# A change to a kernel

A Trainium2 kernel in raw Bass. Each change is traced through the code before it is run; then its result is given, and at the end why.

## The inputs

From the reference program:

~~~python
D_MODEL = 1024
BATCH = 1
SEQ = 256
DEPTH = 1
D_MIX = 2 * D_MODEL
EPS = 1e-6
NEG_INF = -1e30
ATT_WIDTH = D_MIX // 4
ATT_HEAD_DIM = 64
ATT_HEADS = ATT_WIDTH // ATT_HEAD_DIM
MOBA_BLOCK = 256
MOBA_TOPK = 3
MOBA_Q_CHUNK = 32
SSM_WIDTH = D_MIX // 2
SSM_HEAD_DIM = 64
SSM_HEADS = SSM_WIDTH // SSM_HEAD_DIM
SSM_GROUPS = 2
SSM_STATE = 128
SSM_CONV = 4
SSM_CHUNK = 128
SSM_CONV_DIM = SSM_WIDTH + 2 * SSM_GROUPS * SSM_STATE
MLSTM_WIDTH = D_MIX // 4
MLSTM_HEAD_DIM = 128
MLSTM_HEADS = MLSTM_WIDTH // MLSTM_HEAD_DIM
MLSTM_CONV = 4
MLSTM_CHUNK = 128
FFN_HIDDEN = 11 * D_MODEL // 4
FFN_CONV = 3
PROJ_SIZES = (ATT_WIDTH, ATT_WIDTH, ATT_WIDTH,
              SSM_WIDTH, SSM_CONV_DIM, SSM_HEADS,
              2 * MLSTM_WIDTH, MLSTM_WIDTH, MLSTM_WIDTH,
              MLSTM_HEADS, MLSTM_HEADS)
P_IN = sum(PROJ_SIZES)
kernel_name = "hybrid_moba_ssd_mlstm_convglu"
~~~

The reference program's inputs, by name, type and shape:

~~~text
x: float32 [1, 256, 1024]
norm1_w: float32 [1, 1024]
w_in: float32 [1, 1024, 6168]
q_norm_w: float32 [1, 64]
k_norm_w: float32 [1, 64]
ssm_conv_w: float32 [1, 4, 1536]
ssm_conv_b: float32 [1, 1536]
ssm_dt_bias: float32 [1, 16]
ssm_a_log: float32 [1, 16]
ssm_d: float32 [1, 16]
ssm_norm_w: float32 [1, 1024]
mlstm_conv_w: float32 [1, 4, 1024]
mlstm_conv_b: float32 [1, 1024]
mlstm_i_bias: float32 [1, 4]
mlstm_f_bias: float32 [1, 4]
mlstm_norm_w: float32 [1, 512]
w_out: float32 [1, 2048, 1024]
norm2_w: float32 [1, 1024]
ffn_w_up: float32 [1, 1024, 5632]
ffn_conv_w: float32 [1, 3, 2816]
ffn_conv_b: float32 [1, 2816]
ffn_w_down: float32 [1, 2816, 1024]
~~~

## The kernel

This version passes the check below. Parts that the changes do not touch are left out, as marked.

~~~python
from contextlib import ExitStack
import concourse.bass as bass
from concourse import mybir
F32 = mybir.dt.float32
F32R = mybir.dt.float32r
ACT = mybir.ActivationFunctionType
ALU = mybir.AluOpType
AX = mybir.AxisListType
P = 128
EPS = 1e-6
NEG = -1e30
def columns(D, SH):
    AW, SW = D // 2, D
    MW = D // 2
# ... lines 15 to 21 left out
    GC = 512
# ... lines 23 to 25 left out
def build(nc, A, out):
    _, T, D = A["x"].shape
    NT = T // P
    KD = D // P
    AW, DH = D // 2, 64
    AH = AW // DH
    SW = D
    SH, NG = SW // 64, 2
    MW = D // 2
    MH = MW // P
    FH = A["w_down"].shape[0] * 2
    FC = FH // P
    FJ = FC // 2
    GC = 512
# ... lines 40 to 42 left out
    assert (T, D, SH, AH, MH) == (256, 1024, 16, 8, 4) and FC % 2 == 0 and FJ % 2 == 1
    GROUPS, _, _ = columns(D, SH)
# ... lines 45 to 50 left out
    with ExitStack() as ctx:
        def sb(name, shape, dt=F32):
            return ctx.enter_context(nc.sbuf_tensor(name, shape, dt))
        def sem(name):
            return ctx.enter_context(nc.semaphore(name))
        x_pad = sb("x_pad", [P, NT, D + 1])
        x_sb = x_pad[:, :, 0:D]
        w_b = sb("w_b", [P, KD + NR * 2048])
        wraw = w_b[:, KD:].rearrange("p (r n) -> p r n", r=NR)
        n1 = w_b[:, 0:KD]
        whi = sb("whi", [P, NR, 2048], F32R)
        wlo = sb("wlo", [P, NR, 2048], F32R)
        hT = sb("hT", [P, KD, 2, T], F32R)
# ... lines 64 to 66 left out
        xn = sb("xn", [P, NT, D])
        yT = xn[:, :, :].rearrange("p a n -> p (a n)").rearrange("p (c t) -> p c t", c=KD)
        stat = sb("stat", [P, 40])
        par = sb("par", [P, P + 4 * FC + 2 + 4 + KD])
        ident = sb("ident", [P, P])
# ... lines 72 to 75 left out
        rdiag = sb("rdiag", [P, NT, P])
# ... lines 77 to 94 left out
        w24 = seg_b[:, 2 * P:2 * P + KD * 68].rearrange("p (k n) -> p k n", k=KD)
# ... lines 96 to 101 left out
        szT = sz_b[:, :].rearrange("p (c t) -> p c t", c=KD)
# ... lines 103 to 108 left out
        Cst = xw_b[:, 512:512 + MH * VA].rearrange("p (h e) -> p h e", h=MH)
        EL = xw_b[:, 0:1024].rearrange("p (c l) -> p c l", c=KD)
        Wm_b = sb("Wm_b", [P, NT * MH * VA])
        Wm = Wm_b[:, 0:1024].rearrange("p (h c t) -> p h c t", h=MH, c=NT)
        w24hi, w24lo = (m[:, :, :].rearrange("p c t -> p (c t)")[:, 0:KD * 68].rearrange("p (k n) -> p k n", k=KD)
                        for m in (mixT_hi, mixT_lo))
        nu = Wm_b[:, :].rearrange("p (c h e) -> p c h e", c=NT, h=MH)
        st_b = sb("st_b", [P, 1024])
        Sst = st_b[:, :].rearrange("p (g n) -> p g n", g=NG)
        sw = st_b[:, :].rearrange("p (c h t) -> p c h t", c=NT, h=MH)
        low = st_b[:, :].rearrange("p (h j t) -> p h j t", h=2, j=2)
        gv = mqkT[:, 0:4, :].rearrange("p (h j) t -> p h j t", h=2)
        cb_b = sb("cb_b", [P, 512])
        cbT = cb_b[:, :].rearrange("p (g c l) -> p g c l", g=NG, c=NT)
        glu = cb_b[:, :].rearrange("p (i t) -> p i t", i=2)
        btok = sb("btok", [P, NG, P])
        gT_hi = mixT_hi[:, 0:4, :].rearrange("p (a i) t -> p a i t", a=2)
        gT_lo = mixT_lo[:, 0:4, :].rearrange("p (a i) t -> p a i t", a=2)
        pj = [ctx.enter_context(nc.psum_tensor(f"pj{i}", [P, 1024], F32)) for i in range(2)]
# ... lines 128 to 134 stand in the diff
            return ap.rearrange("p (b h) e -> p b h e", b=2)[:, :, :, 0:P + 1]
        C_DT, C_LD, C_DTE = (0, 16), (32, 48), 80
        C_G, C_ENM, C_WI = (96, 100), (104, 108), 112
        _, p_n2, p_scw, p_scb, p_mcw, p_mcb, p_mn, p_sn = 0, 8, 16, 64, 76, 108, 116, 120
        p_fcw, p_fcb, p_qn = P, P + 3 * FC, P + 4 * FC
        p_b3 = p_qn + 2
# ... lines 141 to 147 stand in the diff
            seg_exp seg_masked mt_ready y_ps y_added
            kt_ps ktok_ready sc_ps sw_ready cst_ps cst_copied num0_ps nu_part int1_ps int1_done num1_ps
            h_ready mnorm_sq mnorm_ssq mnorm_rt ml_rows mlT_ps mlT_hi mlT_lo
            qk_sq qk_ms qk_rt qk_rows qkT_ps qk_normed s_ps p_masked p_exp p_scaled pT_ps pT_copied o_ps att_hi att_lo
            yg_ready yg_sq yg_sum yg_ssq yg_ms yg_rt yg_r ssmT_hi ssmT_lo x2_att x2_g0
            x2_ps x2_ready ssq2 ms2 rt2 r2_ready rdiag_ready rbc_ps rbc_ready h2_ps h2_hi h2_lo gscaled
            low_copied summed gbase gtap gconv gact gprod ghi glo tail_added last_ps res_ready out_done""".split()
        s = type("Signals", (), {name: sem(name) for name in names})
        wdma = [s.wdma0, s.wdma1, s.wdma2]
        w0_in = [s.w0_in0, s.w0_in1, s.w0_in2, s.w0_in2]
        ld_rows = nc.dram_tensor("ld_rows", [1, SH * T], F32)
        m_rows_d = nc.dram_tensor("m_rows_d", [1, MH * T], F32)
        block = ctx.enter_context(nc.Block())
        def in_unit(u):
            return A["w_in"][(u - 1) * P:u * P, :]
        def out_unit(i):
            return A["w_out"][i * P:(i + 1) * P, :]
        def up_unit(j, half):
# ... lines 166 to 178 left out
        def high(h, part):
            return pj[h][:, :].rearrange("p (j x) -> p j x", j=2)[:, :, part * T:(part + 1) * T]
        TAIL = [(0, 0, 512), (0, 512, 512), (1, 0, 512), (1, 512, 256), (1, 768, 256)]
        def tail_home(k):
            t, at, n = TAIL[k]
            return mx[t][:, at:at + n] if k < 3 else pj[k - 3][:, 0:n]
# ... lines 185 to 190 left out
        def lo_ready(eng, u):
            if isinstance(u, int) and u == 0:
                eng.wait_ge(s.w0_lo, 4)
            elif isinstance(u, int) and u == 1:
                eng.wait_ge(s.w1_lo, 4)
# ... lines 196 to 203 left out
        @block.sync
        def _(sp):
# ... lines 206 to 220 left out
            def spread_el():
                sp.wait_ge(s.st_ps, 1)
                for a in range(2):
                    rows = ld_rows.ap().rearrange("o (c a t) -> o c a t", a=2, t=T)[:, :, a, P:T]
                    sp.dma_start(EL[64 * a:64 * a + 64, :, :], rows.to_broadcast([64, KD, P])).then_inc(s.el_spread, 16)
            rows_jobs = {8: [(keep_rows, ())], 9: [(spread_m, ())], 10: [(spread_ld, (0,)), (spread_ld, (1,))],
                         15: [(spread_el, ())], 18: [(spread_ld, (2,))], 20: [(spread_ld, (3,))]}
            sp.dma_start(x_sb[:, 0, :], A["x"][0, 0:P, :]).then_inc(s.x_in0, 16)
            sp.dma_start(x_sb[:, 1, :], A["x"][0, P:T, :]).then_inc(s.x_in1, 16)
            sp.dma_start(w_b[:, 0:KD + 512], A["w0a"][:, :]).then_inc(s.w0_in0, 16)
            sp.dma_start(w_b[:, KD + 512:KD + 1024], A["w0b"][:, :]).then_inc(s.w0_in1, 16)
            sp.dma_start(w_b[:, KD + 1024:KD + 2048], A["w0c"][:, :]).then_inc(s.w0_in2, 16)
            sp.dma_start(w24, A["w24"].rearrange("p (k n) -> p k n", k=KD)).then_inc(s.w24_in, 16)
# ... lines 234 to 257 left out
            sp.dma_start(out[0, 0:P, :], x_sb[:, 0, :]).then_inc(s.out_done, 16)
            for k in (2, 3, 4):
                t, at, n = TAIL[k]
                sp.wait_ge(s.res_ready, k + 1)
                sp.dma_start(out[0, P:T, at:at + n], x_sb[:, t, at:at + n]).then_inc(s.out_done, 16)
            sp.wait_ge(s.out_done, 16 * 4)
        NCONST = 9
        @block.gpsimd
        def _(pool):
            n = [0]
            def const(ins):
                n[0] += 1
                ins.then_inc(s.consts, 1)
                pool.wait_ge(s.consts, n[0])
            const(pool.memset(ones[:, :], 1.0))
            const(pool.memset(x_pad[:, :, D:D + 1], (EPS * D) ** 0.5))
            const(pool.memset(ident[:, :], 0.0))
            const(pool.affine_select(out=ident[:, :], in_=ident[:, :], compare_op=ALU.not_equal, fill=1.0, base=0,
                                     pattern=[[-1, P]], channel_multiplier=1))
            const(pool.memset(vaug[:, :, :, P:VA], 1.0))
            const(pool.memset(cmask[:, :], 0.0))
            const(pool.affine_select(out=cmask[:, 0:P], in_=cmask[:, 0:P], compare_op=ALU.is_ge, fill=NEG, base=0,
                                     pattern=[[-1, P]], channel_multiplier=1))
            const(pool.affine_select(out=cmask[:, P:384], in_=cmask[:, P:384], compare_op=ALU.is_ge, fill=NEG, base=P,
# ... lines 282 to 287 stand in the diff
            pool.wait_ge(s.w0_lo, 4)
            nc.gpsimd.tensor_tensor(w24lo, w24, w24hi.bitcast(F32), ALU.subtract).then_inc(s.w24_lo, 1)
            def split(u):
                pool.wait_ge(s.hi_done, hi_count(u))
                nc.gpsimd.tensor_tensor(wlo[:, u % NR, :], wraw[:, u % NR, :], whi[:, u % NR, :].bitcast(F32),
                                        ALU.subtract).then_inc(s.lo_pool, 1)
            for u in POOL_UNITS:
                if u < 10:
                    split(u)
            pool.wait_ge(s.w_exp, MH * NT)
            wv = Wm_b[:, 0:1024].rearrange("p (a t) -> p a t", t=P)
            pool.affine_select(out=wv, in_=wv, compare_op=ALU.is_ge, fill=0.0, base=0,
                               pattern=[[0, MH * NT], [1, P]], channel_multiplier=-1).then_inc(s.w_sel, 1)
            for u in POOL_UNITS:
                if 10 <= u < 13:
                    split(u)
            for j in range(4):
                pool.wait_ge(s.seg_exp, 4 * NT * (j + 1))
# ... lines 306 to 311 left out
        @block.scalar
        def _(act):
# ... lines 314 to 320 left out
            def row_norm(ready, ssq, ms, rt, col, between=None):
                for t in range(NT):
# ... lines 323 to 325 left out
                    nc.scalar.activation(junk, x_sb[:, t, :], ACT.Square,
                                         accum_out=stat[:, col + t:col + t + 1]).then_inc(ssq, 1)
                    act.wait_ge(ms, t + 1)
                    r = stat[:, col + 2 + t:col + 3 + t]
                    nc.scalar.activation(r, r, ACT.Sqrt).then_inc(rt, 1)
            def transposed_hi(ps_sem, hi_sem, dst, pcol, banks, only=None):
                for b in range(banks) if only is None else [only]:
                    act.wait_ge(ps_sem, b + 1)
                    for i in range(2):
                        c = 2 * b + i
                        nc.scalar.activation(dst[:, c, :], bank[b][:, i * T:(i + 1) * T], ACT.Copy,
                                             scale=par[:, pcol + c:pcol + c + 1]).then_inc(hi_sem, 1)
# ... lines 338 to 342 left out
            def conv_base(g, b):
# ... lines 344 to 346 left out
                for i in range(2):
                    w, bias = conv_params(g, b, i, 3)
                    k = 2 * b + i
                    nc.scalar.activation(acc[:, b, i, :], pj[g % 2][:, k * T:(k + 1) * T], ACT.Identity,
                                         bias=par[:, bias:bias + 1], scale=par[:, w:w + 1]).then_inc(s.conv_base, 1)
# ... lines 352 to 355 left out
            def rows_softplus():
# ... lines 357 to 359 left out
                nc.scalar.activation(r_e, r_e, ACT.Exp, scale=-1.0).then_inc(s.rows_e, 1)
# ... lines 361 to 363 left out
            def rows_exps():
                act.wait_ge(s.rows_mx, 1)
                nc.scalar.activation(r_dec[:, 0:P], ld[:, 0:P], ACT.Exp, bias=ld[:, P - 1:P], scale=-1.0).then_inc(s.rows_ex, 1)
                nc.scalar.activation(r_enm, r_enm, ACT.Exp, scale=-1.0).then_inc(s.rows_ex, 1)
                nc.scalar.activation(r_wi[:, P:T], mrow[:, P:T], ACT.Exp, bias=mstart[:, 0:1], scale=-1.0).then_inc(s.rows_ex, 1)
            def w_exp():
                act.wait_ge(s.mb_spread, 16)
                act.wait_ge(s.cols_ready, 3)
                for h in range(MH):
                    for c in range(NT):
                        nc.scalar.activation(Wm[:, h, c, :], Wm[:, h, c, :], ACT.Exp, scale=-1.0,
# ... lines 375 to 391 left out
            def mv_copy():
                group_computed(G_MV)
                nc.scalar.copy(vaug[:, :, :, 0:P],
                               pj[G_MV % 2][:, :].rearrange("p (c h d) -> p c h d", c=NT, h=MH)).then_inc(s.mv_ready, 1)
# ... lines 396 to 401 left out
            def qk_square(g):
                group_computed(g)
                nc.scalar.activation(qk_rows[:, g - G_AQ, :], pj[g % 2][:, :], ACT.Square).then_inc(s.qk_sq, 1)
# ... lines 405 to 408 left out
            def qk_evac(i):
                act.wait_ge(s.qkT_ps, i + 1)
                nc.scalar.activation(qkT[:, 4 * i:4 * i + 4, :], mx[0][:, :].rearrange("p (c t) -> p c t", c=4), ACT.Copy,
                                     scale=par[:, p_qn + i:p_qn + i + 1]).then_inc(s.qk_normed, 1)
            def av_copy():
                group_computed(G_AV)
                nc.scalar.copy(v_att, pj[G_AV % 2][:, :].rearrange("p (c n) -> p c n", c=NT)).then_inc(s.av_ready, 1)
            def mo_evac():
                group_computed(G_MO)
                nc.scalar.activation(so, pj[G_MO % 2][:, :].rearrange("p (c n) -> p c n", c=NT), ACT.Sigmoid).then_inc(s.mo_ready, 1)
# ... lines 419 to 422 left out
            def z_evac(i, rows=(0, 1)):
                group_computed(G_Z + i)
                for c in rows:
                    nc.scalar.activation(szT[:, 4 * i + 2 * c:4 * i + 2 * c + 2, :],
                                         pj[(G_Z + i) % 2][:, c * 512:(c + 1) * 512].rearrange("p (b t) -> p b t", b=2),
                                         ACT.Silu).then_inc(s.z_ready, 1)
            def p_exp(h):
                act.wait_ge(s.p_masked, h + 1)
                for t, (a, b) in enumerate(((0, P), (P, 384))):
                    nc.scalar.activation(pr[:, h % 5, a:b], pr[:, h % 5, a:b], ACT.Exp, scale=SCALE_A,
# ... lines 433 to 441 left out
            def m_norm(c):
# ... lines 443 to 446 left out
                nc.scalar.activation(stat[:, 8 + 4 * c:12 + 4 * c], stat[:, 8 + 4 * c:12 + 4 * c], ACT.Sqrt).then_inc(s.mnorm_rt, 1)
# ... lines 448 to 450 left out
            def y_hi(g):
                for c in range(4 * g, 4 * g + 4):
                    nc.scalar.activation(hT_hi[:, c, :], yT[:, c, :], ACT.Copy, scale=par[:, p_sn + c:p_sn + c + 1]).then_inc(s.ssmT_hi, 1)
            def y_root():
                act.wait_ge(s.yg_ms, 1)
                nc.scalar.activation(stat[:, 20:24], stat[:, 20:24], ACT.Sqrt).then_inc(s.yg_rt, 1)
# ... lines 457 to 503 left out
            at(23, att_hi, 1)
            at(23, pT_copy, 5)
            at(23, exp_table)
            at(23, p_exp, 6)
            at(23, p_exp, 7)
            at(23, transposed_hi, s.mlT_ps, s.mlT_hi, mixT_hi[:, 4:8, :], p_mn, 2)
            first_at(25, att_hi, 2)
            first_at(27, att_hi, 3)
            first_at(24, pT_copy, 6)
            at(24, pT_copy, 7)
            for g in range(NG):
                at(25, y_square, g)
                at(26 + g, y_hi, g)
            at(28, y_root)
            def piece_hi(u, k):
                if u == 0:
                    act.wait_ge(w0_in[k], 16)
                else:
                    act.wait_ge(s.wdma1, 16)
# ... lines 523 to 529 stand in the diff
            def root_of_mean(t, ready, done, other):
                act.wait_ge(ready, 16)
                nc.scalar.activation(junk[:, 0:D // 2 + 1], x_pad[:, t, D // 2:D + 1], ACT.Square,
                                     accum_out=stat[:, 4 + t:5 + t]).then_inc(done, 1)
                act.wait_ge(done, 1)
                act.wait_ge(other, 1)
                nc.scalar.activation(stat[:, 2 + t:3 + t], stat[:, 4 + t:5 + t], ACT.Sqrt, bias=stat[:, t:t + 1],
# ... lines 537 to 560 stand in the diff
                    job(*args)
                split(u + 2)
                for job, args in jobs.get(u, []):
                    job(*args)
            def x2_square(half, t):
                act.wait_ge(s.x2_ready, 2 * half + t + 1)
                cs = slice(half * 512, (half + 1) * 512)
                nc.scalar.activation(xn[:, t, cs], x_sb[:, t, cs], ACT.Square,
                                     accum_out=stat[:, 32 + 2 * half + t:33 + 2 * half + t]).then_inc(s.ssq2, 1)
            def x2_hi(half):
                for b in (2 * half, 2 * half + 1):
                    act.wait_ge(s.h2_ps, b + 1)
                    for i in range(2):
                        c = 2 * b + i
                        nc.scalar.activation(hT_hi[:, c, :], bank[b][:, i * T:(i + 1) * T], ACT.Copy,
                                             scale=par[:, p_n2 + c:p_n2 + c + 1]).then_inc(s.h2_hi, 1)
            split(U_FFN + 1)
            x2_square(0, 0)
            x2_square(0, 1)
# ... lines 580 to 583 left out
            nc.scalar.activation(stat[:, 36:38], stat[:, 36:38], ACT.Sqrt).then_inc(s.rt2, 1)
# ... lines 585 to 588 left out
            def gate_base(i, b):
                act.wait_ge(s.gscaled, i + 1)
                for k in range(2):
                    nc.scalar.activation(acc[:, 0, k, :], gr[:, k, :], ACT.Identity,
                                         bias=par[:, bass.ds(i * 2 + (p_fcb + k), 1)],
                                         scale=par[:, bass.ds(i * 2 + (p_fcw + 2 * FC + k), 1)]).then_inc(s.gbase, 1)
            def last_gate(i, b):
                for k in range(2):
# ... lines 597 to 599 left out
                    nc.scalar.activation(acc[:, 0, k, :], gr[:, k, :], ACT.Identity,
                                         bias=par[:, p_fcb + 2 * i + k:p_fcb + 2 * i + k + 1],
                                         scale=par[:, p_fcw + 2 * FC + 2 * i + k:p_fcw + 2 * FC + 2 * i + k + 1]).then_inc(s.gbase, 1)
# ... lines 603 to 634 left out
        @block.vector
        def _(dve):
# ... lines 637 to 642 left out
            def link(ins):
                mark(ins)
                settled()
# ... lines 646 to 655 left out
            def row_norm(ssq, ms, rt, rows, col, before=None):
                for t in range(NT):
                    if before:
                        before(t)
                    r = stat[:, col + 2 + t:col + 3 + t]
                    dve.wait_ge(ssq, t + 1)
                    nc.vector.tensor_scalar(r, stat[:, col + t:col + t + 1], 1.0 / D, EPS, ALU.mult, ALU.add).then_inc(ms, 1)
                    dve.wait_ge(rt, t + 1)
                    link(nc.vector.reciprocal(r, r))
                    nc.vector.tensor_scalar(xn[:, t, :], x_sb[:, t, :], r, None, ALU.mult).then_inc(rows, 1)
# ... lines 666 to 673 left out
            def rows_softplus():
                dve.wait_ge(s.small_ps, 1)
                mark(nc.vector.tensor_scalar(r_u[:, 0, :], bank[0][0:16, 0:T], bias3[0:16, 0:1], None, ALU.add))
                link(nc.vector.tensor_scalar(r_u[:, 1, :], bank[0][32:48, 0:T], -1.0, None, ALU.mult))
                mark(nc.vector.tensor_scalar(r_u[0:4, 1, :], r_u[0:4, 1, :], bias3[0:4, 1:2], None, ALU.subtract))
                link(nc.vector.tensor_scalar(r_li, bank[0][64:68, 0:T], bias3[64:68, 2:3], None, ALU.add))
# ... lines 680 to 683 left out
                link(nc.vector.scalar_tensor_tensor(out=r_e, in0=r_v, scalar=1.0, in1=r_e, op0=ALU.subtract, op1=ALU.subtract))
                dve.wait_ge(s.rows_l, 1)
                link(nc.vector.tensor_tensor(r_l, r_l, r_e, ALU.subtract))
                link(nc.vector.scalar_tensor_tensor(out=r_u, in0=r_u, scalar=0.0, in1=r_l, op0=ALU.max, op1=ALU.add))
            def rows_scans():
                dve.wait_ge(s.expa_r, 1)
                link(nc.vector.tensor_scalar(r_dta, r_u[:, 0, :], expa[:, 0:1], -1.0, ALU.mult, ALU.mult))
                for c in range(NT):
                    q = slice(c * P, (c + 1) * P)
# ... lines 693 to 695 left out
                link(nc.vector.tensor_tensor(r_g, r_li, r_cumf, ALU.subtract))
                link(nc.vector.tensor_tensor_scan(mrow[:, 0:P], ones[0:4, :], r_g[:, 0:P], 0.0, ALU.mult, ALU.max))
                link(nc.vector.tensor_tensor(mstart[:, :], r_cumf[:, P - 1:P], mrow[:, P - 1:P], ALU.add))
                link(nc.vector.tensor_tensor_scan(mrow[:, P:T], ones[0:4, :], r_g[:, P:T], mstart[:, 0:1], ALU.mult, ALU.max))
# ... lines 700 to 708 left out
            def conv_taps(g, b):
                dve.wait_ge(s.conv_base, 4 * g + 2 * b + 2)
                for back in (1, 2, 3):
                    for i in range(2):
# ... lines 713 to 715 left out
                        ins = nc.vector.scalar_tensor_tensor(out=acc[:, b, i, back:T], in0=pj[g % 2][:, k * T:(k + 1) * T - back],
# ... lines 717 to 724 left out
            def xs_evac(c, half):
                dve.wait_ge(s.xs_ps, 2 * c + half + 1)
                ps = bank[2 * c + half].rearrange("p (h d) -> p h d", h=8)
                cs = slice(half * GC, (half + 1) * GC)
                def of(ap):
                    return ap.rearrange("p (h d) -> p h d", h=8)
                if c == 0:
                    nc.vector.tensor_tensor(of(xw_b[:, cs]), ps, heads(cols[:, C_DTE + 8 * half:C_DTE + 8 * half + 8], 64), ALU.mult)
                d = C_DT[c] + 8 * half
                nc.vector.tensor_tensor(of(xdt[:, c, cs]), ps, heads(cols[:, d:d + 8], 64), ALU.mult).then_inc(s.xs_done, 1)
# ... lines 735 to 779 left out
            def m_rows(c):
                dve.wait_ge(s.nu_part, c + 1)
                den = stat[:, 24 + 4 * c:28 + 4 * c]
                raw = nu[:, c, :, P:P + 1].rearrange("p h o -> p (h o)")
                link(nc.vector.scalar_tensor_tensor(out=den, in0=raw, scalar=-1.0, in1=raw, op0=ALU.mult, op1=ALU.max))
                link(nc.vector.tensor_tensor(den, den, cols[:, C_ENM[c]:C_ENM[c] + 4], ALU.max))
                link(nc.vector.reciprocal(den, den))
                nv = nu[:, c, :, 0:P]
                nc.vector.tensor_tensor(nv, nv, heads(den, P), ALU.mult).then_inc(s.h_ready, 1)
            def m_ssq(c):
                dve.wait_ge(s.mnorm_sq, c + 1)
                st = stat[:, 8 + 4 * c:12 + 4 * c]
                link(nc.vector.tensor_reduce(st, junk[:, c * 512:(c + 1) * 512].rearrange("p (h d) -> p h d", h=MH), AX.X, ALU.add))
                nc.vector.tensor_scalar(st, st, 1.0 / P, EPS, ALU.mult, ALU.add).then_inc(s.mnorm_ssq, 1)
            def m_gate(c):
                dve.wait_ge(s.mnorm_rt, c + 1)
                dve.wait_ge(s.mo_ready, 1)
                st = stat[:, 8 + 4 * c:12 + 4 * c]
                link(nc.vector.reciprocal(st, st))
                nv = nu[:, c, :, 0:P]
                link(nc.vector.tensor_tensor(nv, nv, heads(st, P), ALU.mult))
                nc.vector.tensor_tensor(nv, nv, so[:, c, :].rearrange("p (h d) -> p h d", h=MH), ALU.mult).then_inc(s.ml_rows, 1)
            def qk_ssq(i):
                dve.wait_ge(s.qk_sq, i + 1)
                r = sums2[:, i, :]
                link(nc.vector.tensor_reduce(r, qk_rows[:, i, :].rearrange("p (a d) -> p a d", d=DH), AX.X, ALU.add))
                nc.vector.tensor_scalar(r, r, 1.0 / DH, EPS, ALU.mult, ALU.add).then_inc(s.qk_ms, 1)
            def qk_scale(i):
                dve.wait_ge(s.qk_rt, i + 1)
                r = sums2[:, i, :]
                link(nc.vector.reciprocal(r, r))
                nc.vector.tensor_tensor(qk_rows[:, i, :].rearrange("p (a d) -> p a d", d=DH),
                                        pj[(G_AQ + i) % 2][:, :].rearrange("p (a d) -> p a d", d=DH), heads(r, DH),
                                        ALU.mult).then_inc(s.qk_rows, 1)
            def p_mask(h):
# ... lines 815 to 820 left out
                link(nc.vector.tensor_tensor(p, bank[h % 2][:, 0:384], cmask[:, :], ALU.add))
                mark(nc.vector.tensor_reduce(sums[:, h, 0:1], p[:, 0:P], AX.X, ALU.max))
                link(nc.vector.tensor_reduce(sums[:, h, 1:2], p[:, P:384], AX.X, ALU.max))
                nc.vector.tensor_scalar(sums[:, h, 2:4], sums[:, h, 0:2], -SCALE_A, None, ALU.mult).then_inc(s.p_masked, 1)
            def p_scale(h):
                dve.wait_ge(s.p_exp, 2 * h + 2)
                link(nc.vector.reciprocal(sums[:, h, 6:8], sums[:, h, 4:6]))
# ... lines 828 to 839 left out
            def y_sum(g):
                dve.wait_ge(s.yg_sq, g + 1)
                q = 4 * g
                link(nc.vector.tensor_tensor(szT[:, q:q + 2, :], szT[:, q:q + 2, :], szT[:, q + 2:q + 4, :], ALU.add))
# ... lines 844 to 849 left out
            def y_ms():
                dve.wait_ge(s.yg_ssq, 1)
                nc.vector.tensor_scalar(stat[:, 20:24], bank[0][:, 0:4], 1.0 / GC, EPS, ALU.mult, ALU.add).then_inc(s.yg_ms, 1)
            def y_inverse():
                dve.wait_ge(s.yg_rt, 1)
                nc.vector.reciprocal(stat[:, 20:24], stat[:, 20:24]).then_inc(s.yg_r, 1)
            def add_att():
                dve.wait_ge(s.unit_done, U_OUT + 4)
                for t in range(NT):
                    nc.vector.tensor_tensor(x_sb[:, t, :], x_sb[:, t, :], pj[t][:, :], ALU.add).then_inc(s.x2_att, 1)
            def add_ssm():
                dve.wait_ge(s.unit_done, U_OUT + 6)
                dve.wait_ge(s.yg_r, 1)
                for t in range(NT):
                    dve.wait_ge(s.x2_att, t + 1)
                    nc.vector.scalar_tensor_tensor(out=x_sb[:, t, :], in0=mx[t][:, :], scalar=stat[:, 20 + 2 * t:21 + 2 * t],
                                                   in1=x_sb[:, t, :], op0=ALU.mult, op1=ALU.add).then_inc(s.x2_g0, 1)
# ... lines 867 to 915 left out
            at(23, p_scale, 6)
            at(23, p_scale, 7)
            at(23, transposed_lo, s.mlT_hi, s.mlT_lo, mixT_hi[:, 4:8, :], mixT_lo[:, 4:8, :], p_mn, 2)
            for g in range(NG):
                at(24, y_gate, g)
                at(25, y_sum, g)
                if g == 1:
                    at(27, y_ms)
                at(26 + g, y_lo, g)
            at(28, add_att)
            at(29, y_inverse)
            at(30, add_ssm)
            def piece_lo(u, k):
                cs = slice(k * 512, (k + 1) * 512)
                if u == 0 and k == 0:
                    dve.wait_ge(s.w0_first, 1)
                else:
                    dve.wait_ge((s.w0_hi, s.w1_hi)[u], k + u)
                nc.vector.tensor_tensor(wlo[:, u, cs], wraw[:, u, cs], whi[:, u, cs].bitcast(F32),
                                        ALU.subtract).then_inc((s.w0_lo, s.w1_lo)[u], 1)
            def h_lo(c):
# ... lines 937 to 967 stand in the diff
                h_lo(c)
            for k in range(4):
                piece_lo(1, k)
            dve.wait_ge(s.par_in, 16)
            for u in range(U_FFN - 1):
                for job, args in first_jobs.get(u, []):
                    job(*args)
                split(u + 2)
                for job, args in jobs.get(u, []):
                    job(*args)
            def add_mix(half, t):
                if half and t:
                    dve.wait_ge(s.unit_done, U_FFN)
                else:
                    dve.wait_ge(s.x2_ps, 2 * half + t + 1)
                cs = slice(half * 512, (half + 1) * 512)
                dve.wait_ge(s.x2_g0, t + 1)
                nc.vector.scalar_tensor_tensor(out=x_sb[:, t, cs], in0=pj[t][:, cs], scalar=stat[:, 21 + 2 * t:22 + 2 * t],
                                               in1=x_sb[:, t, cs], op0=ALU.mult, op1=ALU.add).then_inc(s.x2_ready, 1)
# ... lines 987 to 994 left out
            def x2_ms():
                dve.wait_ge(s.ssq2, 4)
                link(nc.vector.tensor_tensor(stat[:, 36:38], stat[:, 32:34], stat[:, 34:36], ALU.add))
                nc.vector.tensor_scalar(stat[:, 36:38], stat[:, 36:38], 1.0 / D, EPS, ALU.mult, ALU.add).then_inc(s.ms2, 1)
            def x2_root():
                dve.wait_ge(s.rt2, 1)
                nc.vector.reciprocal(stat[:, 38:40], stat[:, 36:38]).then_inc(s.r2_ready, 1)
                dve.wait_ge(s.r2_ready, 1)
                for t in range(NT):
                    nc.vector.tensor_scalar(rdiag[:, t, :], ident[:, :], stat[:, 38 + t:39 + t], None, ALU.mult).then_inc(s.rdiag_ready, 1)
# ... lines 1005 to 1083 left out
            def add_out(src, k):
                t, at, n = TAIL[k]
                rows = x_sb[:, t, at:at + n]
                return nc.vector.scalar_tensor_tensor(out=rows, in0=src, scalar=stat[:, 38 + t:39 + t], in1=rows, op0=ALU.mult, op1=ALU.add)
            dve.wait_ge(s.unit_done, U_FFN + 3 * FJ - 1)
            nc.vector.scalar_tensor_tensor(out=x_sb[:, 1, 512:1024], in0=mx[1][:, 512:1024], scalar=stat[:, 39:40], in1=x_sb[:, 1, 512:1024],
# ... lines 1090 to 1095 left out
        @block.tensor
        def _(pe):
# ... lines 1098 to 1102 left out
            def channels_first(ps, slot, half, turned=None, pieces=None, between=None):
                for k in range(4):
# ... lines 1105 to 1111 left out
                    for c in range(4):
                        w = slice(k * 512 + c * P, k * 512 + (c + 1) * P)
                        ins = products(ps[:, c * T:(c + 1) * T], whi[:, slot, w], wlo[:, slot, w], hT_hi[:, kk, :], hT_lo[:, kk, :],
                                       kk == 0 and c % 2 == 0, kk == KD - 1, shared=True)
                return ins
            def tokens_first(ps, slot, half):
                for k in range(4):
                    kk = half * 4 + k
                    w = slice(k * 512, (k + 1) * 512)
                    for t in range(NT):
                        q = slice(t * P, (t + 1) * P)
                        ins = products(ps[:, t * 512:(t + 1) * 512], hT_hi[:, kk, q], hT_lo[:, kk, q],
                                       whi[:, slot, w], wlo[:, slot, w], kk == 0, kk == KD - 1)
                return ins
            def rows_times_pair(dst, a_hi, a_lo, slot, first, last, ready=None, z_read=False, ffn=False):
                for k in range(2):
                    if ready:
                        ready(k)
                    for t in range(NT):
                        if z_read and k == 0:
                            pe.wait_ge(s.z_ready, NT * (t + 1))
                        q = slice(t * P, (t + 1) * P)
                        for half in range(2):
                            w = slice(k * 1024 + half * 512, k * 1024 + (half + 1) * 512)
                            ins = products(dst[t][:, half * 512:(half + 1) * 512], a_hi[k][:, q], a_lo[k][:, q],
                                           whi[:, slot, w], wlo[:, slot, w], first and k == 0, last and k == 1 and (not ffn or t == half == 1))
                return ins
            def transpose(dst, src, k=P):
                return nc.tensor.transpose(dst, src, ident[0:k, 0:k])
            def mm(dst, a, b, start=True, stop=True):
                return nc.tensor.matmul(dst, a, b, start=start, stop=stop)
            def turn_rows(rows_sem, ps_sem):
                for t in range(NT):
                    pe.wait_ge(rows_sem, t + 1)
                    for c in range(KD):
# ... lines 1147 to 1169 stand in the diff
                    else:
                        pe.wait_ge(s.w0_hi, k)
# ... lines 1172 to 1180 stand in the diff
                                         start=False, stop=False, skip_group_check=True)
                    pe.wait_ge(s.lo_T, k + 1)
                    for c in range(4):
                        ins = nc.tensor.matmul(ps[:, c * T:(c + 1) * T], whi[:, 0, k * 512 + c * P:k * 512 + (c + 1) * P], hT_lo[:, k, :],
                                               start=False, stop=False, skip_group_check=True)
                return ins
            def small_proj():
                pe.wait_ge(s.w24_lo, 1)
                pe.wait_ge(s.lo_T, 5)
                for k in range(KD):
                    pe.wait_ge(s.lo_T, k + 1)
                    ins = products(bank[0][0:68, 0:T], w24hi[:, k, :], w24lo[:, k, :],
                                   hT_hi[:, k, :], hT_lo[:, k, :], k == 0, k == KD - 1)
                ins.then_inc(s.small_ps, 1)
            def cols_turn():
                pe.wait_ge(s.rows_sc, 1)
                pe.wait_ge(s.rows_ex, 3)
                lo, hi = slice(0, P), slice(P, T)
# ... lines 1199 to 1213 left out
            def bc():
                pe.wait_ge(s.conv_act, 6)
                pe.wait_ge(s.xs_done, 2)
                for g in range(NG):
                    for c in range(NT):
                        q = slice(c * P, (c + 1) * P)
                        k = 2 * g + c
                        ins = mm(bank[0][:, k * P:(k + 1) * P], xbcT[:, 8 + g, q], xbcT[:, 10 + g, q])
# ... lines 1222 to 1225 left out
            def state():
                pe.wait_ge(s.bc_copied, 2)
                pe.wait_ge(s.xs_done, 4)
                mm(bank[2], btok[:, 0, :], xw_b[:, 0:GC])
                mm(bank[3][:, 0:3 * P], btok[:, 1, :], xw_b[:, GC:GC + 3 * P])
                mm(bank[3][:, 3 * P:GC], btok[:, 1, :], xw_b[:, GC + 3 * P:2 * GC]).then_inc(s.st_ps, 1)
            def inter():
                pe.wait_ge(s.st_copied, 1)
                for g in range(NG):
                    for i in range(4):
                        ins = mm(bank[2 + g][:, i * P:(i + 1) * P], Sst[:, g, i * P:(i + 1) * P], xbcT[:, 10 + g, P:T])
                ins.then_inc(s.inter_ps, 1)
            def y_out(j):
# ... lines 1239 to 1245 left out
                for c in range(NT):
                    for h in range(4):
                        hh = 4 * j + h
                        rows = slice(64 * (h % 2), 64 * (h % 2) + 64)
                        ins = mm(bank[2][rows, h // 2 * T + c * P:h // 2 * T + (c + 1) * P], xdt[:, c, hh * 64:(hh + 1) * 64],
# ... lines 1251 to 1258 left out
            def scores(c):
# ... lines 1260 to 1264 left out
                q = slice(c * P, (c + 1) * P)
                for h in range(MH):
                    ins = mm(bank[3][:, h * P:(h + 1) * P], mqkT[:, 4 + h, q], mqkT[:, h, q])
                ins.then_inc(s.sc_ps, 1)
            def four_mm(lhs, rhs, signal, home=1):
                for h in range(MH):
                    ins = mm(mx[home][:, (h // 2) * 512 + (h % 2) * VA:(h // 2) * 512 + (h % 2) * VA + P + 1], lhs(h), rhs(h))
# ... lines 1272 to 1297 left out
            def s_out(h):
# ... lines 1299 to 1301 left out
                hp = slice(64 * (h % 2), 64 * (h % 2) + 64)
                q, k = qkT[hp, h // 2, :], qkT[hp, 4 + h // 2, :]
                mm(bank[h % 2][:, 0:P], q[:, 0:P], k[:, 0:P])
                mm(bank[h % 2][:, P:384], q[:, P:T], k).then_inc(s.s_ps, 1)
# ... lines 1306 to 1314 left out
            def o_out(h):
# ... lines 1316 to 1320 left out
                mm(o[:, 0:T], v_att[:, 0, 64 * h:64 * h + 64], pT[:, h % 4, 0:T], True, False)
                mm(o[:, P:T], v_att[:, 1, 64 * h:64 * h + 64], pT[:, h % 4, T:384], False, True).then_inc(s.o_ps, 1)
# ... lines 1323 to 1330 left out
            def y_ssq():
                pe.wait_ge(s.yg_sum, NG)
                pe.wait_ge(s.mlT_lo, MH)
                for t in range(NT):
                    for g in range(NG):
                        ins = mm(bank[0][:, 2 * t + g:2 * t + g + 1], szT[:, 4 * g, t * P:(t + 1) * P], ones[:, 0:1])
# ... lines 1337 to 1356 left out
            at(17, qk_turn, 1)
            for r in range(2):
                at(18 + r, s_out, 2 * r)
                at(18 + r, s_out, 2 * r + 1)
            for r in range(5):
                if r < 4:
                    at(21 + r, pT_out, 2 * r)
                if r == 0:
                    at(21, s_out, 4)
                    at(21, s_out, 5)
                if r > 0:
                    at(26 if r == 4 else 21 + r, o_out, 2 * r - 2)
                    at(26 if r == 4 else 21 + r, o_out, 2 * r - 1)
                if r < 4:
                    at(21 + r, pT_out, 2 * r + 1)
                if r == 1:
                    at(22, s_out, 6)
                    at(22, s_out, 7)
# ... lines 1375 to 1381 stand in the diff
            read_by = [(s.conv_done, 2 * g + 2) for g in range(NCONV)] + [
                (s.mv_ready, 1), (s.qk_rows, 1), (s.qk_rows, 2), (s.mo_ready, 1), (s.av_ready, 1)]
            for u in range(U_OUT):
                g, half = divmod(u, 2)
                if half == 0 and g >= 2:
                    pe.wait_ge(*read_by[g - 2])
                if u >= 2:
                    lo_ready(pe, u)
                kind = channels_first if g < NCONV or g >= G_Z else tokens_first
                if u == 0:
                    first_unit(pj[0]).then_inc(s.unit_done, 1)
                elif u == 1:
                    channels_first(pj[0], u, half, s.lo_T, s.w1_lo).then_inc(s.unit_done, 1)
                else:
                    kind(pj[g % 2], u % NR, half).then_inc(s.unit_done, 1)
                for job, args in jobs.get(u, []):
                    job(*args)
            def mix(kc):
# ... lines 1400 to 1410 left out
            for i, kc in enumerate(OUT_PAIRS[:-1]):
# ... lines 1412 to 1419 left out
                rows_times_pair(mx if 4 <= i < 6 else pj, [a for a, _ in parts], [b for _, b in parts], u % NR, i in (0, 4, 6), i in (3, 5),
# ... lines 1421 to 1423 left out
            def last_pair(half, t):
                kc, u = OUT_PAIRS[-1], U_FFN - 1
                for k in range(2):
                    a_hi, a_lo = mix(kc + k)
                    w = slice(k * 1024 + half * 512, k * 1024 + (half + 1) * 512)
                    ins = products(pj[t][:, half * 512:(half + 1) * 512], a_hi[:, t * P:(t + 1) * P], a_lo[:, t * P:(t + 1) * P],
                                   whi[:, u % NR, w], wlo[:, u % NR, w], False, k == 1)
                return ins
            def x2_turn(half):
                for t in range(NT):
                    pe.wait_ge(s.x2_ready, 2 * half + t + 1)
                    for c in range(4 * half, 4 * half + 4):
                        ins = transpose(bank[c // 2][:, (c % 2) * T + t * P:(c % 2) * T + (t + 1) * P], x_sb[:, t, c * P:(c + 1) * P])
                        if t == NT - 1 and c % 2:
                            ins.then_inc(s.h2_ps, 1)
            def spread_r():
                pe.wait_ge(s.rdiag_ready, NT)
                for t in range(NT):
                    ins = mm(bank[0][:, t * P:(t + 1) * P], ones[:, :], rdiag[:, t, :])
# ... lines 1443 to 1457 left out
            def up(h, slot, ks, turned=None):
                for k in ks:
                    if turned:
                        pe.wait_ge(turned, k + 1)
                    for j in range(2):
                        w = slice(k * 256 + j * P, k * 256 + (j + 1) * P)
                        ps = pj[h][:, j * 512:(j + 1) * 512]
                        if k < KD - 1:
                            nc.tensor.matmul(ps, whi[:, slot, w], hT[:, k, :, :], start=k == 0, stop=False, skip_group_check=True)
                        ins = nc.tensor.matmul(ps[:, 0:T], wlo[:, slot, w], hT[:, k, 0, :], start=False, stop=False, skip_group_check=True)
                        if k == KD - 1:
# ... lines 1469 to 1472 left out
            first, rest = range(KD // 2), range(KD // 2, KD)
# ... lines 1474 to 1480 left out
            def step(i, b, first=False, last=False):
                for h in range(2):
                    pe.wait_ge(s.summed, i * 2 + (h + 1))
                    lo_ready(pe, step_unit(i, h))
                    up(h, step_slot(h), range(KD)).then_inc(s.unit_done, 1)
# ... lines 1486 to 1489 left out
            def tail(k, c):
                t, at, n = TAIL[k]
                q, w = slice(t * P, (t + 1) * P), slice(c * 1024 + at, c * 1024 + at + n)
# ... lines 1493 to 1504 left out
def laid_out(inputs):
    import numpy as np
    x = np.ascontiguousarray(inputs["x"])
    D = x.shape[2]
    KD = D // P
    SH = inputs["ssm_d"].shape[1]
    groups, o_dt, o_if = columns(D, SH)
# ... lines 1512 to 1514 left out
    FC = FH // P
# ... lines 1516 to 1519 left out
    w24 = np.zeros((P, KD, 68), np.float32)
    for c, n, o in ((0, SH, o_dt), (32, 4, o_if + 4), (64, 4, o_if)):
        w24[:, :, c:c + n] = w_in[:, o:o + n].reshape(KD, P, n).transpose(1, 0, 2)
    par = np.zeros((P, P + 4 * FC + 2 + 4 + KD), np.float32)
# ... lines 1524 to 1537 left out
    par[:, col:col + KD] = np.repeat(np.asarray(inputs["ssm_d"])[0], D // SH).reshape(KD, P).transpose(1, 0)
    w_rows = np.concatenate([rows_to_lines(w_in[:, o:o + 512], 4) for o in groups])
    return {
        "x": x,
        "w0a": np.concatenate([np.asarray(inputs["norm1_w"]).reshape(KD, P).transpose(1, 0), w_rows[0:P, 0:512]], axis=1),
# ... lines 1543 to 1545 left out
        "w24": w24.reshape(P, KD * 68),
        "par": par,
        "w_out": np.concatenate([rows_to_lines(w_out[kc * P:(kc + 2) * P, :], 2) for kc in OUT_PAIRS]),
        "w_up": np.concatenate([rows_to_lines(w, KD) for w in up]),
# ... lines 1550 to 1567 left out
~~~

## The check

Each version is built for the chip and then run in the instruction-level simulator with its race detector on. The run must end, and the outputs must be finite and agree with the reference within bounds. A version can fail by a data race, a semaphore race, a deadlock, NaN or inf, wrong values, a read of memory that it has not written, or a refusal by the build. The simulator fills memory that was never written with NaN and refuses most reads of bytes that still belong to an earlier tile.

## Change 1, to the kernel above

~~~diff
--- before.py
+++ after.py
@@ -128,7 +128,7 @@
         mx = [ctx.enter_context(nc.psum_tensor(f"mx{i}", [P, 1024], F32)) for i in range(2)]
         bank = [mx[0][:, 0:512], mx[0][:, 512:1024], mx[1][:, 0:512], mx[1][:, 512:1024]]
         def turned_home(c):
-            return bank[c % 4][:, c // 4 * T:(c // 4 + 1) * T]
+            return bank[c][:, 0:T] if c < 4 else pj[1][:, (c - 4) * T:(c - 3) * T]
         four_low, four = (m[:, :].rearrange("p (b x) -> p b x", b=2)[:, :, 0:2 * VA]
                           .rearrange("p b (h e) -> p b h e", e=VA)[:, :, :, 0:P + 1] for m in mx)
         def four_of(ap):
@@ -141,7 +141,7 @@
         p_D = p_b3 + 4
         bias3 = par[:, p_b3:p_b3 + 4]
         names = """x_in0 x_in1 par_in w24_in consts wdma0 wdma1 wdma2 hi_done lo_done lo_pool unit_done
-            w0_in0 w0_in1 w0_in2 w0_first w0_hi w0_lo w1_hi w1_lo ssq0_left ssq0_right ssq1_left ssq1_right rt1 xn_rows xn_act hT_ps hi_T lo_T w24_hi w24_lo small_ps
+            w0_in0 w0_in1 w0_in2 w0_first w0_hi w0_lo w1_hi w1_lo ssq0_left ssq0_right ssq1_left ssq1_right root_inv diag0 diag1 rt1 xn_first xn_second hT_ps hi_T lo_T w24_hi w24_lo small_ps
             rows_abs rows_e rows_v rows_l expa_r rows_mx rows_kept mb_spread ldb_even ldb_odd rows_ex rows_sc cols_ps cols_ready
             w_exp w_sel vec conv_base conv_done conv_act mv_ready mo_ready av_ready z_ready
             xs_ps xs_done bc_ps bc_copied st_ps st_copied el_spread el_ready inter_ps inter_read inter_done
@@ -282,6 +282,8 @@
                                      pattern=[[-1, T]], channel_multiplier=1))
             const(pool.memset(mrow[:, :], 0.0))
             assert n[0] == NCONST
+            pool.wait_ge(s.root_inv, 1)
+            nc.gpsimd.tensor_scalar(rdiag[:, 0, :], ident[:, :], stat[:, 2:3], None, ALU.mult).then_inc(s.diag0, 1)
             pool.wait_ge(s.w0_in0, 16)
             pool.tensor_copy(whi[:, 0, 0:512], wraw[:, 0, 0:512]).then_inc(s.w0_first, 1)
             pool.wait_ge(s.w24_hi, 1)
@@ -523,7 +525,7 @@
                 cs = slice(k * 512, (k + 1) * 512)
                 nc.scalar.copy(whi[:, u, cs], wraw[:, u, cs]).then_inc((s.w0_hi, s.w1_hi)[u], 1)
             def h_hi(c):
-                act.wait_ge(s.hT_ps, c + 1)
+                act.wait_ge(s.hT_ps, c + 1 if c < 4 else KD)
                 nc.scalar.activation(hT_hi[:, c, :], turned_home(c), ACT.Copy, scale=n1[:, c:c + 1]).then_inc(s.hi_T, 1)
             nc.scalar.preload_act_table(ACT.Sqrt)
             act.wait_ge(s.consts, 2)
@@ -537,24 +539,21 @@
                                      scale=1.0 / D).then_inc(s.rt1, 1)
             root_of_mean(0, s.x_in0, s.ssq0_right, s.ssq0_left)
             root_of_mean(1, s.x_in1, s.ssq1_right, s.ssq1_left)
+            act.wait_ge(s.root_inv, 1)
+            nc.scalar.activation(xn[:, 0, D // 2:D], x_sb[:, 0, D // 2:D], ACT.Copy, scale=stat[:, 2:3]).then_inc(s.xn_first, 1)
             act.wait_ge(s.w0_in0, 16)
             h_hi(0)
             h_hi(1)
             piece_hi(0, 1)
-            act.wait_ge(s.xn_rows, 1)
-            nc.scalar.activation(xn[:, 0, D // 2:D], x_sb[:, 0, D // 2:D], ACT.Copy, scale=stat[:, 2:3]).then_inc(s.xn_act, 1)
+            h_hi(2)
             piece_hi(0, 2)
-            h_hi(2)
             h_hi(3)
             piece_hi(0, 3)
             act.wait_ge(s.w24_in, 16)
             nc.scalar.copy(w24hi, w24).then_inc(s.w24_hi, 1)
-            h_hi(4)
-            h_hi(5)
-            piece_hi(1, 0)
-            h_hi(6)
-            h_hi(7)
-            for k in (1, 2, 3):
+            for c in range(4, KD):
+                h_hi(c)
+            for k in range(4):
                 piece_hi(1, k)
             for u in range(U_FFN - 1):
                 for job, args in first_jobs.get(u, []):
@@ -937,31 +936,25 @@
                 dve.wait_ge(s.hi_T, c + 1)
                 nc.vector.scalar_tensor_tensor(out=hT_lo[:, c, :], in0=turned_home(c), scalar=n1[:, c:c + 1],
                                                in1=hT_hi[:, c, :].bitcast(F32), op0=ALU.mult, op1=ALU.subtract).then_inc(s.lo_T, 1)
-            def x_scale(t, cs):
-                nc.vector.tensor_scalar(xn[:, t, cs], x_sb[:, t, cs], stat[:, 2 + t:3 + t], None, ALU.mult).then_inc(s.xn_rows, 1)
             left, right = slice(0, D // 2), slice(D // 2, D)
-            block, others = slice(0, P), slice(P, D // 2)
             def part_of_mean(t, ready, done):
                 dve.wait_ge(ready, 16)
                 nc.vector.scalar_tensor_tensor(out=xn[:, t, left], in0=x_sb[:, t, left], scalar=1.0 / D, in1=x_sb[:, t, left], op0=ALU.mult,
                                                op1=ALU.mult, accum_out=stat[:, t:t + 1]).then_inc(done, 1)
             def inverse_root(t):
                 dve.wait_ge(s.rt1, t + 1)
-                link(nc.vector.reciprocal(stat[:, 2 + t:3 + t], stat[:, 2 + t:3 + t]))
+                nc.vector.reciprocal(stat[:, 2 + t:3 + t], stat[:, 2 + t:3 + t]).then_inc(s.root_inv, 1)
+            dve.wait_ge(s.consts, 4)
             part_of_mean(0, s.x_in0, s.ssq0_left)
             inverse_root(0)
-            x_scale(0, block)
             part_of_mean(1, s.x_in1, s.ssq1_left)
-            x_scale(0, others)
             inverse_root(1)
-            x_scale(1, block)
-            x_scale(1, others)
+            dve.wait_ge(s.root_inv, 2)
+            nc.vector.tensor_scalar(rdiag[:, 1, :], ident[:, :], stat[:, 3:4], None, ALU.mult).then_inc(s.diag1, 1)
             piece_lo(0, 0)
             h_lo(0)
-            x_scale(1, right)
-            piece_lo(0, 1)
-            h_lo(1)
-            for k in (2, 3):
+            nc.vector.tensor_scalar(xn[:, 1, right], x_sb[:, 1, right], stat[:, 3:4], None, ALU.mult).then_inc(s.xn_second, 1)
+            for k in (1, 2, 3):
                 piece_lo(0, k)
                 h_lo(k)
             for c in range(4, KD):
@@ -1147,23 +1140,27 @@
                         ins = transpose(bank[c // 2][:, (c % 2) * T + t * P:(c % 2) * T + (t + 1) * P], xn[:, t, c * P:(c + 1) * P])
                         if t == NT - 1 and c % 2:
                             ins.then_inc(ps_sem, 1)
-            def turn_block(t, c):
-                return transpose(turned_home(c)[:, t * P:(t + 1) * P], xn[:, t, c * P:(c + 1) * P])
+            def turn_scaled(t, c):
+                return mm(turned_home(c)[:, t * P:(t + 1) * P], x_sb[:, t, c * P:(c + 1) * P], rdiag[:, t, :])
             def turn_first():
-                for t in range(NT):
-                    for c in range(4):
-                        pe.wait_ge(s.xn_rows, 2 * t + (2 if c else 1))
-                        ins = turn_block(t, c)
-                        if t == NT - 1:
-                            ins.then_inc(s.hT_ps, 1)
-            def turn_more(c):
-                pe.wait_ge(s.xn_act, 1)
-                pe.wait_ge(s.xn_rows, 5)
-                pe.wait_ge(s.lo_T, c - 3)
-                turn_block(0, c)
-                turn_block(1, c).then_inc(s.hT_ps, 1)
+                pe.wait_ge(s.diag0, 1)
+                for c in range(4):
+                    turn_scaled(0, c)
+                pe.wait_ge(s.diag1, 1)
+                for c in range(4):
+                    turn_scaled(1, c).then_inc(s.hT_ps, 1)
+                pe.wait_ge(s.xn_first, 1)
+                turn_right(0)
+            def turn_right(t):
+                for c in range(4, KD):
+                    ins = transpose(turned_home(c)[:, t * P:(t + 1) * P], xn[:, t, c * P:(c + 1) * P])
+                    if t == NT - 1:
+                        ins.then_inc(s.hT_ps, 1)
             def first_unit(ps):
                 for k in range(4):
+                    if k == 1:
+                        pe.wait_ge(s.xn_second, 1)
+                        turn_right(1)
                     pe.wait_ge(s.hi_T, k + 1)
                     if k == 0:
                         pe.wait_ge(s.w0_first, 1)
@@ -1172,9 +1169,6 @@
                     for c in range(4):
                         nc.tensor.matmul(ps[:, c * T:(c + 1) * T], whi[:, 0, k * 512 + c * P:k * 512 + (c + 1) * P], hT_hi[:, k, :],
                                          start=k == 0 and c % 2 == 0, stop=False, skip_group_check=True)
-                    if k >= 2:
-                        turn_more(2 * k)
-                        turn_more(2 * k + 1)
                     pe.wait_ge(s.w0_lo, k + 1)
                     for c in range(4):
                         nc.tensor.matmul(ps[:, c * T:(c + 1) * T], wlo[:, 0, k * 512 + c * P:k * 512 + (c + 1) * P], hT_hi[:, k, :],
@@ -1375,7 +1369,7 @@
             at(23, ml_turn)
             at(26, y_ssq)
             pe.wait_ge(s.consts, 1)
-            for _ in range(16):
+            for _ in range(12):
                 mm(bank[3][:, 0:P], ones[:, :], ones[:, :])
             pe.wait_ge(s.consts, 4)
             turn_first()
~~~

### Trace

1. Hunks in order.
 - `turned_home`: c 0..3 goes to `bank[c][:, 0:T]`. c 4..7 goes to `pj[1]` columns (c-4)*256.
 - Names: adds `root_inv diag0 diag1 xn_first xn_second`, drops `xn_rows xn_act`.
 - GpSimd: waits `root_inv` 1, writes `rdiag[:, 0, :]`, increments `diag0`.
 - Scalar: `h_hi` waits 8 for c>=4. The `xn[:, 0, right]` scaling moves earlier. The orders of `h_hi` and `piece_hi` change.
 - Vector: the `x_scale` calls are gone. `inverse_root` signals `root_inv`. `rdiag[:, 1, :]` and `xn[:, 1, right]` are written.
 - Tensor: `turn_scaled` is a matmul of `x_sb` with `rdiag`. `turn_right` transposes `xn`. `turn_more` is removed.
 - Warm-up matmuls go from 16 to 12.

2. Homes. `pj[1]` is [P,1024] fp32, two banks. c=4 takes 0:256 and c=5 takes 256:512 (first bank); c=6 takes 512:768 and c=7 takes 768:1024 (second bank). The last column is 1024, in bounds. c=0..3 each have their own bank.

3. Semaphores. The list nets three more names. Adding the list line by line gives about 151, under the 256 that the Trainium skill's overview gives. The removed names `xn_rows` and `xn_act` have printed uses only in removed lines.

4. Is the arithmetic right? `mm(dst, x_sb[:, t, c*P:(c+1)*P], rdiag[:, t, :])` computes lhsT.T @ rhs. Row i, column j is the sum over token p of x[p, c*128+i]*diag[p,j], which is x[j, c*128+i]*r[j]. That is the scaled transpose that was there before. Both operands are fp32 in SBUF and the output is 128 columns of PSUM. `mm` starts with start=True. The t=1 matmul clears the bits of bank c but not the data of columns 0:128, and nothing accumulates there, so both halves stand.

5. Who writes `rdiag` and `ident` before the reads? GpSimd issues `ident` as consts 3 and 4 and waits each itself, so its own read is ordered. Vector reads `ident` after the added `dve.wait_ge(s.consts, 4)`. `rdiag[:, 0, :]` is wholly written before `diag0`, `rdiag[:, 1, :]` before `diag1`, and PE waits for each. The later writer `x2_root` stands behind the whole chain of units and x2 work, so PE's early reads are past. GpSimd `tensor_scalar` touches only SBUF, so the bar on PSUM does not stop it.

6. `x_sb` as a PE operand: PE has no direct wait on `x_in0`. `diag0` follows `root_inv` 1, which follows `rt1` 1, before which Scalar did `act.wait_ge(ready, 16)` on `x_in0`. For t=1, `diag1` follows `root_inv` 2, `rt1` 2 and `x_in1`. Ordered.

7. `stat` hazards. `reciprocal` on stat[:, 2] comes after `rt1` 1. Scalar and GpSimd read it after `root_inv` 1. Vector reads stat[:, 3] after its own `dve.wait_ge(s.root_inv, 2)`, which replaces the lost `link`. Scalar's second root writes column 3, disjoint from column 2. Can the second reciprocal satisfy the wait for 1? Both increments come from Vector's strict FIFO, and `part_of_mean(1)` and the wait for `rt1` 2 stand between them, so the first increment is the first.

8. `xn` left halves: `part_of_mean` writes squares there, and `turn_right` reads only c>=4, the right halves. xn[:, 0, 512:1024] is written by Scalar before `xn_first`, xn[:, 1, right] by Vector before `xn_second`. PE waits for each before the respective `turn_right`. No stale or unwritten bytes.

9. Deadlock walk.
 - Vector: consts 4, part 0, `rt1` 1 (Scalar needs `ssq0_left`, already sent), `root_inv` 1, part 1, `rt1` 2, `root_inv` 2, `diag1`.
 - Scalar: both roots need only the parts. It then waits `root_inv` 1, sends `xn_first`, and h_hi(0) waits `hT_ps` 1.
 - GpSimd: `root_inv` 1, `diag0`, then `w0_first`.
 - PE: `diag0`, `diag1`, `hT_ps` 1..4, `xn_first` (issued before any `h_hi`), turn_right(0).
 - Unit 0, k=0: `hi_T` 1, `w0_first`, `w0_lo` 1, `lo_T` 1. Vector gives these with piece_lo(0,0) and h_lo(0), then sends `xn_second` without needing PE.
 - k=1: turn_right(1) takes `hT_ps` to 8, then `hi_T` 2 and `w0_hi` 1 come from h_hi(1) and piece_hi(0,1).
 - k=3: `hi_T` 4 and `w0_hi` 3 are issued before the `w24_in` wait. Vector piece_lo(0,3) waits `w0_hi` 3. All advance.
 - Scalar h_hi(4..7) wait 8, already met by k=1, then `piece_hi(1,0..3)`. Vector h_lo(4..7) come before piece_lo(1,k), which wait `w1_hi` k+1. No cycle.

10. PE writes against PSUM reads. In turn_first, h_hi(0) may start after `hT_ps` 1 while PE writes bank[1], a different bank. turn_right(1) increments at c=4 while c=5 still writes the same bank. Does Scalar read too soon? `act.wait_ge(s.hT_ps, c + 1 if c < 4 else KD)` holds it until all of c=7 is done. Vector waits on `hi_T` 5, later still. Unit 0 and unit 1 accumulate in `pj[0]`, so the interleaved transposes clear no open group.

11. Does unit 2 (g=1, `pj[1]`) overwrite homes still being read? `read_by` starts at g=2. Unit 1 is `channels_first(pj[0], u, half, s.lo_T, s.w1_lo)` with kk 4..7. Its exact waits are in lines left out, but it receives `lo_T`, whose count 8 certifies h_lo(7) has read `pj[1]` and written `hT_lo[7]`, which unit 1 consumes. `small_proj` reuses bank[0] only after `pe.wait_ge(s.lo_T, 5)`, beyond h_lo(0). The warm-ups on bank[3] precede turn_scaled on the same in-order PE.

12. Two readers in one bank: h_lo(4) on Vector reads `pj[1]` 0:256 after `hi_T` 5, and Scalar may then be in h_hi(5), reading 256:512 of the same bank. Likewise c=6 and c=7. Formerly adjacent c lay in different banks. The Trainium skill's PSUM page says that read against read also collides on the chip. The bytes are disjoint and nothing is written, so there is no data dependency, and values in a simulated run would not change. Whether the check's detector reports two reads is not shown. Of the visible code, `conv_taps` waits 4g+2b+2, keeping banks apart, and the waits of `transposed_lo` are left out, so neither settles it. This remains the open risk.

13. Values otherwise: `h_hi` and `h_lo` use the same n1 scale. n1 arrives with `w0_in0`, which Scalar waits for before h_hi(0), and `hi_T` carries it to Vector. fp32 products with one non-zero term per sum bring at most tiny rounding.

14. Weighing. Ordering, coverage, bank reuse against PE writes and progress all close. The riskiest new access is turned blocks 4..7 in `pj[1]`, closed by the `KD` wait before reading and by `lo_T` before unit 2. The read-read bank sharing of step 12 is the only possible fault; it would be a bank conflict. The forecast is a pass with that reservation.

Verdict before the run: it passes the check (chance of passing: 77 in 100).

### Result

The version failed with a data race.

~~~text
PsumBankConflict: PSUM bank conflict (core 0): DVE READ(pj1) and the earlier Activation READ(pj1) both use PSUM bank 2, partitions 0-31, and nothing orders them: the earlier instruction is Activation instruction #15 and engine DVE is only synchronized with Activation instructions through #14.
Prior Instruction I-278 : ACT Activation wait:S[hT_ps]>=8 out=[dt.float32r@hT_set+2560:[[4096, 128], [1, 256]]] in=[dt.float32@pj1_set+256:[[1024, 128], [1, 256]], 0, dt.float32@w_b_set+5:[[6152, 128], [1, 1]], 0] func=ActivationFunctionType.Copy  update:S[hi_T]++1
Current Instruction I-871 : DVE TensorScalarPtr wait:S[hi_T]>=5 out=[dt.float32r@hT_set+2304:[[4096, 128], [1, 256]]] in=[dt.float32@pj1_set:[[1024, 128], [1, 256]], dt.float32@w_b_set+4:[[6152, 128], [1, 1]], dt.float32@hT_set+2048:[[4096, 128], [1, 256]]] op0=AluOpType.mult reverse0=False op1=AluOpType.subtract reverse1=False apply_transpose=False is_tensor_scalar_addr=False is_scalar_tensor_tensor=True is_tensor_tensor_scan=False negate_second_output=False  update:S[lo_T]++1
~~~

## Trying a fix

Step 12 named this fault: I-278 is `h_hi(5)` reading `pj1` from 256, I-871 is `h_lo(4)` reading from 0, one bank. The new `turned_home` line set it off. Alternating banks cures neighbours; blocks 6 and 7 then need a wait for `h_lo(4)` and `h_lo(5)`.

~~~diff
--- before.py
+++ after.py
@@ -129,5 +129,6 @@
         bank = [mx[0][:, 0:512], mx[0][:, 512:1024], mx[1][:, 0:512], mx[1][:, 512:1024]]
         def turned_home(c):
-            return bank[c][:, 0:T] if c < 4 else pj[1][:, (c - 4) * T:(c - 3) * T]
+            at = c % 2 * 512 + (c // 2 - 2) * T
+            return bank[c][:, 0:T] if c < 4 else pj[1][:, at:at + T]
         four_low, four = (m[:, :].rearrange("p (b x) -> p b x", b=2)[:, :, 0:2 * VA]
                           .rearrange("p b (h e) -> p b h e", e=VA)[:, :, :, 0:P + 1] for m in mx)
@@ -527,4 +528,6 @@
             def h_hi(c):
                 act.wait_ge(s.hT_ps, c + 1 if c < 4 else KD)
+                if c >= 6:
+                    act.wait_ge(s.lo_T, c - 1)
                 nc.scalar.activation(hT_hi[:, c, :], turned_home(c), ACT.Copy, scale=n1[:, c:c + 1]).then_inc(s.hi_T, 1)
             nc.scalar.preload_act_table(ACT.Sqrt)
~~~

Blocks 4 to 7 start at columns 0, 512, 256 and 768, disjoint and in bounds. `h_hi(6)` follows `h_lo(4)`, `h_hi(7)` follows `h_lo(5)`, and each `h_lo` needs only its own `hi_T`, so no cycle forms. Later `lo_T` increments follow the counted ones on Vector. The remaining risk is a second fault further on, such as the first reuse of `pj[1]` or a later write of `rdiag`, behind left-out waits; it looks small. Chance of passing: 88 in 100.

The patched version passed the check.

The run confirms that alternating banks plus the two `lo_T` waits removes the reported conflict and that nothing behind it fails the check. It does not show that either hunk suffices alone, and the patched version was not run on a chip. This is a cure: each added wait orders two readers of one bank. It gives up the overlap of `h_hi(6)` with `h_lo(4)` and of `h_hi(7)` with `h_lo(5)`.

## Why change 1 failed

The rule is that of the Trainium skill's PSUM page: ScalarE and VectorE may not access one bank on the same partitions at the same time, two reads of disjoint columns included. Before the change the `c % 4` homes kept neighbours in different banks, and `turn_more` waited for `lo_T` at `c - 3` before it refilled a bank.

A chip would be exposed too: that page measures such overlapping reads as raising `PSUM_COLLISION` and mostly returning wrong data.

The trace in hindsight. Step 12 found exactly this pair and then let it go. It wrote that the "bytes are disjoint and nothing is written, so there is no data dependency" and left the detector open, although it had just cited the page that makes read against read a collision. The printed waits, `hT_ps` at `KD` for Scalar and `hi_T` at `c + 1` for Vector, already show that the order is missing. Step 14 then called a definite missing order a reservation.

Step 12 is right that adjacent blocks formerly lay in different banks.

Step 10 holds for what it tests, PE writes against readers, and it tests no pair of readers. Step 14 nevertheless called blocks 4 to 7 closed by the `KD` wait and by `lo_T` before unit 2. Those waits order the readers against PE, not Scalar against Vector.

Step 9 says that Vector gives all four counts that unit 0 waits for at k=0. Vector gives `w0_lo` and `lo_T`; `hi_T` comes from Scalar's `h_hi(0)` and `w0_first` from GpSimd. Its finding of no cycle stands. Step 3's "about 151" is wrong: the printed list has 147 names, still below 256.

To carry over. When a change moves two PSUM blocks into one bank, list every pair of accesses by two different engines among TensorE, ScalarE and VectorE to that bank in one 32-partition quadrant, reads included. Require an order for each pair, by a wait or a chain of waits; disjoint columns do not close it.
